# A change to a kernel

A Trainium2 kernel in Tile. Each change is traced through the code before it is run; then its result is given, and at the end why.

## The inputs

From the reference program:

~~~python
D_MODEL = 2048
BATCH = 1
SEQ = 256
DEPTH = 2
HEAD_DIM = 128
MIX_WIDTH = D_MODEL
A_HEADS = 4
A_NOPE = 128
A_ROPE = 64
A_V = 128
Q_LORA_RANK = 448
KV_LORA_RANK = 512
B_HEADS = 6
B_KV_HEADS = 2
B_GROUP = B_HEADS // B_KV_HEADS
GRID_W = 64
C_HEADS = 6
C_BRANCHES = ((128, 1), (512, 4), (2048, 16))
D_FF = 4 * D_MODEL
ROPE_THETA = 10000.0
Q_BLOCK = 128
EPS = 1e-6
NEG_INF = -1e30
IN_SIZES = (Q_LORA_RANK, KV_LORA_RANK, A_ROPE,
            B_HEADS * HEAD_DIM, B_KV_HEADS * HEAD_DIM, B_KV_HEADS * HEAD_DIM,
            C_HEADS * HEAD_DIM, C_HEADS * HEAD_DIM, C_HEADS * HEAD_DIM)
IN_WIDTH = sum(IN_SIZES)
OUT_SIZES = (A_HEADS * A_V, B_HEADS * HEAD_DIM, C_HEADS * HEAD_DIM)
kernel_name = "hymba_style_mla_gqa2d_dilated_encoder"
_drawn_inputs = setup_inputs
def setup_inputs(seed: int = 0) -> dict:
    key = jax.random.key(seed)
    ks = jax.random.split(key, 16)
    f32 = jnp.float32
    def nrm(k, shape, scale):
        return jax.random.normal(k, shape, f32) * scale
    def gain(k, shape):
        return 1.0 + 0.02 * jax.random.normal(k, shape, f32)
    return {
        "x": jax.random.normal(ks[0], (BATCH, SEQ, D_MODEL), f32),
        "ln1_g": gain(ks[1], (DEPTH, D_MODEL)),
        "w_in": nrm(ks[2], (DEPTH, D_MODEL, IN_WIDTH), D_MODEL ** -0.5),
        "g_q_a": gain(ks[3], (DEPTH, Q_LORA_RANK)),
        "w_uq": nrm(ks[4], (DEPTH, Q_LORA_RANK, A_HEADS * (A_NOPE + A_ROPE)), Q_LORA_RANK ** -0.5),
        "g_kv_a": gain(ks[5], (DEPTH, KV_LORA_RANK)),
        "w_ukv": nrm(ks[6], (DEPTH, KV_LORA_RANK, A_HEADS * (A_NOPE + A_V)), KV_LORA_RANK ** -0.5),
        "g_qn_b": gain(ks[7], (DEPTH, HEAD_DIM)),
        "g_kn_b": gain(ks[8], (DEPTH, HEAD_DIM)),
        "g_out": gain(ks[9], (DEPTH, MIX_WIDTH)),
        "w_out": nrm(ks[10], (DEPTH, MIX_WIDTH, D_MODEL), MIX_WIDTH ** -0.5),
        "ln2_g": gain(ks[11], (DEPTH, D_MODEL)),
        "w_ff1": nrm(ks[12], (DEPTH, D_MODEL, D_FF), D_MODEL ** -0.5),
        "w_ff2": nrm(ks[13], (DEPTH, D_FF, D_MODEL), D_FF ** -0.5),
        "ln_f_g": gain(ks[14], (D_MODEL,)),
    }
def setup_inputs(seed=0):
    import zlib
    import numpy as np
    out = dict(_drawn_inputs(seed))
    spreads = {}
    factors = {'g_q_a': 8.0,
     'g_kv_a': 4.593,
     'g_qn_b': 6.376,
     'g_kn_b': 6.73,
     'g_out': 2.99,
     'ln2_g': 3.117,
     'ln_f_g': 2.822}
    for name, (base, spread) in spreads.items():
        noise = np.random.default_rng([zlib.crc32(name.encode()), seed]).standard_normal(out[name].shape)
        drawn = base * np.exp(spread * noise) if base else spread * noise
        out[name] = __import__('jax').numpy.asarray(drawn.astype(out[name].dtype))
    for name, factor in factors.items():
        out[name] = (out[name] * factor).astype(out[name].dtype)
    return out
~~~

## The kernel

This version passes the check below.

~~~python
import math
from collections import defaultdict
from contextlib import ExitStack
import concourse.bass as bass
import concourse.tile as tile
from concourse import mybir
from concourse.masks import make_identity
from concourse._compat import with_exitstack
F32 = mybir.dt.float32
F32R = mybir.dt.float32r
AF = mybir.ActivationFunctionType
ALU = mybir.AluOpType
AX = mybir.AxisListType
PSUM = bass.MemoryType.PSUM
P = 128
T = 256
D = 2048
KT = 16
DEPTH = 2
EPS = 1e-6
NG = 58
HL_BUFS = 5
RAW_BUFS = 3
WARM = 12
def split_chunks(u, n):
    if u == 0:
        return [512, 512, 1024]
    return [n] if n <= 1024 else [n // 2, n // 2]
GROUP = {"s": 0, "a": 0, "b": 0, "u": 1, "v": 0, "c": 0, "o": 2, "p": 2, "w": 2, "f": 3, "g": 4}
NGROUP = 5
def layer_units():
    names = [f"s{c}" for c in range(4)] + [f"a{m}" for m in range(4, 8)]
    names += ["b0", "b1", "un", "b2", "b3", "ur", "b4", "b5", "uk", "b6", "b7", "uv"]
    names += [f"v{k}" for k in range(8)]
    names += [f"c{m}" for m in range(12)]
    names += [f"o{m}" for m in range(8)]
    names += [f"p{m}" for m in range(8, 16)]
    names += [f"w{j}" for j in range(4)]
    for q in range(4):
        names += [f"f{16 * q + m}" for m in range(16)]
        names += [f"g{16 * q + m}" for m in range(16)]
    cols = {"ur": 1024, "o": 1280, "w": 1536}
    return [(n, cols.get(n, cols.get(n[0], 2048))) for n in names]
UNITS = layer_units()
POS = {n: i for i, (n, _) in enumerate(UNITS)}
X2_ORDER = list(range(8, 16)) + list(range(8))
@with_exitstack
def kernel_body(
    ctx: ExitStack,
    tc: tile.TileContext,
    xin: bass.AP,
    ws: list,
    gains: bass.AP,
    tabs: bass.AP,
    out: bass.AP,
):
    nc = tc.nc
    pe, act, dve, pool, sp = nc.tensor, nc.scalar, nc.vector, nc.gpsimd, nc.sync
    ctx.enter_context(tc.manual_schedule())
    const = ctx.enter_context(tc.tile_pool(name="const", bufs=1))
    sb = ctx.enter_context(tc.tile_pool(name="sb", bufs=1))
    ps = ctx.enter_context(tc.tile_pool(name="ps", bufs=1, space=PSUM))
    uid = [0]
    def nm(s):
        uid[0] += 1
        return f"{s}_{uid[0]}"
    def ring(dt=F32):
        return sb.tile([P, 512], dt, tag="ring", name=nm("ring"), bufs=26)
    def hxt():
        return sb.tile([P, 512], F32R, tag="hx", name=nm("hx"), bufs=16)
    def t1k():
        return sb.tile([P, T], F32, tag="t", name=nm("t"), bufs=6)
    def z2():
        return sb.tile([P, 512], F32, tag="z2", name=nm("z2"), bufs=4)
    def stat(n):
        return sb.tile([P, n], F32, tag=f"st{n}", name=nm("st"), bufs=8)
    def accbank():
        return ps.tile([P, 512], F32, tag="acc", name=nm("acc"), bufs=4)
    def attbank():
        return ps.tile([P, 512], F32, tag="att", name=nm("att"), bufs=3)
    units = [(l,) + u for l in range(DEPTH) for u in UNITS]
    chunks = []
    unit_chunks = []
    off = defaultdict(int)
    unit_src = []
    for u, (l, name, n) in enumerate(units):
        ids = []
        g = l * NGROUP + GROUP[name[0]]
        unit_src.append((g, off[g], n))
        off[g] += P * n
        o = 0
        for c in split_chunks(u, n):
            ids.append(len(chunks))
            chunks.append((u, o, c))
            o += c
        unit_chunks.append(ids)
    raw_t, hi_t, lo_t = {}, {}, {}
    loaded = [0]
    splitted = [0]
    def load_part(u, c0, c1):
        g, o, n = unit_src[u]
        if c0 == 0:
            raw_t[u] = sb.tile([P, 2048], F32, tag="raw", name=nm("raw"), bufs=RAW_BUFS)
        src = ws[g][o:o + P * n].rearrange("(p n) -> p n", n=n)
        sp.dma_start(out=raw_t[u][:, c0:c1], in_=src[:, c0:c1])
    def load_to(u):
        while loaded[0] < min(u, len(units)):
            load_part(loaded[0], 0, unit_src[loaded[0]][2])
            loaded[0] += 1
    def split_to(c):
        while splitted[0] < min(c, len(chunks)):
            k = splitted[0]
            u, o, n = chunks[k]
            load_to(u + 1)
            t = raw_t[u][:, o:o + n]
            hi = sb.tile([P, 1024], F32R, tag="hi", name=nm("hi"), bufs=HL_BUFS)
            lo = sb.tile([P, 1024], F32R, tag="lo", name=nm("lo"), bufs=HL_BUFS)
            act.activation(out=hi[:, :n], in_=t, func=AF.Copy)
            dve.tensor_tensor(out=lo[:, :n], in0=t, in1=hi[:, :n].bitcast(F32), op=ALU.subtract)
            hi_t[k], lo_t[k] = hi, lo
            splitted[0] += 1
            if k == unit_chunks[u][-1]:
                load_to(u + 1 + RAW_BUFS)
    ones = const.tile([P, P], F32, name="ones")
    pool.memset(ones, 1.0)
    small = ps.tile([P, 512], F32, name="small")
    for _ in range(WARM):
        pe.matmul(small[:, :P], ones, ones, start=True, stop=True)
    g_sb = const.tile([P, 2 * NG + 16], F32, name="g_sb")
    act.dma_start(out=g_sb, in_=gains)
    warm = const.tile([P, 1], F32, name="warm")
    act.activation(out=warm, in_=ones[:, 0:1], func=AF.Exp)
    xt = [const.tile([P, 2 * T], F32, name=f"xt{g}") for g in range(8)]
    parts = [(0, 0, 512), (0, 512, 1024), (0, 1024, 2048), (1, 0, 1024), (1, 1024, 2048), (2, 0, 1024),
             (2, 1024, 2048)]
    for g in range(8):
        sp.dma_start(out=xt[g], in_=xin[g])
        if g == 0:
            load_part(*parts.pop(0))
        if parts:
            load_part(*parts.pop(0))
    loaded[0] = RAW_BUFS
    ones_r = const.tile([P, P], F32R, name="ones_r")
    pool.tensor_copy(out=ones_r, in_=ones)
    ident = const.tile([P, P], F32, name="ident")
    make_identity(nc, ident)
    nhalf = const.tile([P, 16], F32, name="nhalf")
    pool.memset(nhalf, -0.5)
    def xs(m):
        return xt[m // 2][:, (m % 2) * T:(m % 2 + 1) * T]
    def gcol(l, base, k):
        c = l * NG + base + k
        return g_sb[:, c:c + 1]
    G_LN1, G_LN2, G_OUT, G_QA, G_KVA, G_QN, G_KN = 0, 16, 32, 48, 52, 56, 57
    def scaled_split(dst, src, g):
        act.activation(out=dst[:, :T], in_=src, func=AF.Copy, scale=g)
        dve.scalar_tensor_tensor(out=dst[:, T:], in0=src, scalar=g, in1=dst[:, :T].bitcast(F32),
                                 op0=ALU.mult, op1=ALU.subtract)
    def new_acc():
        return sb.tile([P, T], F32, tag="sacc", name=nm("sacc"), bufs=3)
    def add_sq(acc, src, first, n=P):
        if first:
            pool.tensor_tensor(out=acc[:n], in0=src, in1=src, op=ALU.mult)
            return
        s = sb.tile([P, 512], F32, tag="sq", name=nm("sq"), bufs=2)
        pool.tensor_tensor(out=s[:n, :T], in0=src, in1=src, op=ALU.mult)
        pool.tensor_tensor(out=acc[:n], in0=acc[:n], in1=s[:n, :T], op=ALU.add)
    nsum = [0]
    def sums_tile():
        nsum[0] += 1
        c = 16 * (nsum[0] % 8)
        return small[:, c:c + 16]
    def token_sums(b, col, src):
        for tb in range(2):
            pe.matmul(b[:, col + tb:col + tb + 1], src[:, tb * P:(tb + 1) * P], ones[:, 0:1],
                      start=True, stop=True)
    def rsqrt_mean(sums, n, w):
        ms = stat(w)
        r = stat(w)
        dve.tensor_scalar(out=ms, in0=sums, scalar1=1.0 / n, scalar2=EPS, op0=ALU.mult, op1=ALU.add)
        pool.tensor_tensor(out=r, in0=ms, in1=nhalf[:, :w], op=ALU.pow)
        return r
    def bcast_diag(r):
        d = sb.tile([P, 512], F32R, tag="sq", name=nm("diag"), bufs=2)
        for i in range(2):
            dve.tensor_scalar(out=d[:, i * P:(i + 1) * P], in0=ident, scalar1=r[:, i:i + 1], scalar2=None,
                              op0=ALU.mult)
        for i in range(2):
            dve.scalar_tensor_tensor(out=d[:, T + i * P:T + (i + 1) * P], in0=ident, scalar=r[:, i:i + 1],
                                     in1=d[:, i * P:(i + 1) * P].bitcast(F32), op0=ALU.mult, op1=ALU.subtract)
        return d
    def bcast_mm(d, b=None):
        if b is None:
            b = small[:, T:]
        pe.matmul(b, ones_r, d[:, :T], start=True, stop=False)
        pe.matmul(b, ones_r, d[:, T:], start=False, stop=True)
        return b
    def bcast_copy(b):
        t = rb_tile()
        act.activation(out=t, in_=b, func=AF.Copy)
        return t
    def rb_tile():
        return sb.tile([P, T], F32, tag="rb", name=nm("rb"), bufs=2)
    def zevac(acc, dst):
        t = t1k()
        act.activation(out=t, in_=acc[:, T:], func=AF.Copy)
        dve.tensor_tensor(out=dst, in0=acc[:, :T], in1=t, op=ALU.add)
    def resid3(acc, m):
        t = t1k()
        act.activation(out=t, in_=acc[:, T:], func=AF.Copy)
        dve.tensor_tensor(out=xs(m), in0=acc[:, :T], in1=xs(m), op=ALU.add)
        pool.tensor_tensor(out=xs(m), in0=xs(m), in1=t, op=ALU.add)
    def resid(acc, m):
        dve.tensor_tensor(out=xs(m), in0=acc[:, :T], in1=xs(m), op=ALU.add)
        dve.tensor_tensor(out=xs(m), in0=acc[:, T:], in1=xs(m), op=ALU.add)
    sched = defaultdict(list)
    nslots = len(units)
    per_layer = nslots // DEPTH
    slot_pe = {}
    slot_ev = {}
    def wtile(i, t, w=P):
        o = t * w
        for c in unit_chunks[i]:
            n = chunks[c][2]
            if o < n:
                return hi_t[c][:, o:o + w], lo_t[c][:, o:o + w]
            o -= n
    def mm_tile(i, t0, srcs, acc):
        n = len(srcs)
        for k in range(n):
            h, lo = wtile(i, t0 + k)
            s = srcs[k]
            pe.matmul(acc, h, s, start=k == 0, stop=False)
            pe.matmul(acc[:, T:], lo, s[:, :T], start=False, stop=k == n - 1)
    def layer(l):
        base = l * per_layer
        st = layer_state[l]
        def at(name, pos, f, d=0):
            i = POS[name] if isinstance(name, str) else name
            sched[base + i + d, pos].append(f)
        def define(name, f, e):
            slot_pe[base + POS[name]], slot_ev[base + POS[name]] = f, e
        hx = st["hx"]
        def load_tables():
            st["ta"] = ring()
            act.dma_start(out=st["ta"], in_=tabs[0])
            st["tb"] = ring()
            act.dma_start(out=st["tb"], in_=tabs[1])
        def gain_tables():
            for k, gi in (("tbq", G_QN), ("tbk", G_KN)):
                t = ring()
                dve.tensor_scalar(out=t, in0=st["tb"], scalar1=gcol(l, gi, 0), scalar2=None, op0=ALU.mult)
                st[k] = t
        def rope32(z, tab):
            zc = z.rearrange("p (a t) -> p a t", t=T)
            t2 = z2()
            c = tab[:, 0:T].unsqueeze(1).to_broadcast([P, 2, T])
            s_ = tab[:, T:2 * T].unsqueeze(1).to_broadcast([P, 2, T])
            v2 = t2.rearrange("p (a t) -> p a t", t=T)
            for eng, d, s in ((dve, 96, 64), (pool, 0, 32), (pool, 32, 0), (pool, 64, 96)):
                eng.tensor_tensor(out=v2[d:d + 32], in0=zc[s:s + 32], in1=s_[s:s + 32], op=ALU.mult)
            pool.tensor_tensor(out=zc, in0=zc, in1=c, op=ALU.mult)
            return z, t2
        def rope_add(t1, t2):
            dve.tensor_tensor(out=t1, in0=t1, in1=t2, op=ALU.add)
            return t1
        def split_tile(z, eng):
            hi, lo = ring(F32R), ring(F32R)
            act.activation(out=hi, in_=z, func=AF.Copy)
            eng.tensor_tensor(out=lo, in0=z, in1=hi.bitcast(F32), op=ALU.subtract)
            return hi, lo
        def gemm_acc(name, t0, srcs, acc=None):
            if acc is None:
                acc = accbank()
            mm_tile(base + POS[name], t0, srcs, acc)
            return acc
        at("s1", "post", load_tables)
        at("s3", "post", gain_tables)
        def a_ev(m, acc):
            st["z", m] = t1k()
            zevac(acc, st["z", m])
        def a_hi(m):
            z = st["z", m]
            d = ring(F32R)
            st.setdefault("cq" if m < 4 else "ckv", []).append(d)
            g = gcol(l, G_QA, m) if m < 4 else gcol(l, G_KVA, m - 4)
            act.activation(out=d[:, :T], in_=z, func=AF.Copy, scale=g)
        def a_lo(m):
            z = st["z", m]
            d = st["cq"][m] if m < 4 else st["ckv"][m - 4]
            g = gcol(l, G_QA, m) if m < 4 else gcol(l, G_KVA, m - 4)
            dve.scalar_tensor_tensor(out=d[:, T:], in0=z, scalar=g, in1=d[:, :T].bitcast(F32),
                                     op0=ALU.mult, op1=ALU.subtract)
            if m == 3:
                st["kr"] = sb.tile([P, T], F32, tag="kr", name=nm("kr"), bufs=1)
                dve.tensor_copy(out=st["kr"][64:128], in_=z[64:128])
        def a_sq(m):
            z = st["z", m]
            if m % 4 == 0:
                st["accq" if m < 4 else "acckv"] = new_acc()
            if m == 3:
                add_sq(st["accq"], z[0:64], False, 64)
            else:
                add_sq(st["accq" if m < 4 else "acckv"], z, m % 4 == 0)
        for m in range(8):
            for f in (a_hi, a_lo, a_sq):
                at("s3" if m < 4 else f"a{m}", "post", lambda f=f, m=m: f(m), 1)
        def mk_s(c):
            def f():
                if c == 0:
                    st["accs"] = [accbank() for _ in range(4)]
                for k in range(4):
                    s = hx[4 * c + k]
                    for m in range(4):
                        h, lo = wtile(base + POS[f"s{c}"], 4 * k + m)
                        a = st["accs"][m]
                        pe.matmul(a, h, s, start=c + k == 0, stop=False)
                        pe.matmul(a[:, T:], lo, s[:, :T], start=False, stop=c + k == 6)
            def e():
                if c == 3:
                    for m in range(4):
                        a_ev(m, st["accs"][m])
            define(f"s{c}", f, e)
        def mk_a(m):
            def f():
                st["acc"] = gemm_acc(f"a{m}", 0, hx, attbank() if m < 6 else None)
            define(f"a{m}", f, lambda: a_ev(m, st["acc"]))
        for m in range(4):
            mk_s(m)
            mk_a(4 + m)
        def sums(key, *srcs):
            def f():
                b = st["sum_" + key] = sums_tile()
                for i, s in enumerate(srcs):
                    token_sums(b, 2 * i, s())
            return f
        def diag(key):
            def f():
                st["diag"] = bcast_diag(st[key])
            return f
        def bmm():
            st["bc"] = bcast_mm(st["diag"])
        def bcp(key):
            def f():
                st[key] = bcast_copy(st["bc"])
            return f
        def r1_fin():
            r1 = st["r1"] = rsqrt_mean(st["sum_x"][:, 0:2], D, 2)
            st["r1sq"], st["r1h"] = stat(2), stat(2)
            dve.tensor_tensor(out=st["r1sq"], in0=r1, in1=r1, op=ALU.mult)
            dve.tensor_scalar(out=st["r1h"], in0=r1, scalar1=1.0 / math.sqrt(128), scalar2=None, op0=ALU.mult)
        at("a6", "ext", sums("x", lambda: st["accx"]))
        at("a7", "pre", r1_fin)
        at("a7", "post", diag("r1"))
        at("a7", "ext", bmm)
        at("b0", "pre", bcp("r1b"))
        def kpe():
            z, ta = st["kr"], st["ta"]
            k = ring(F32R)
            t1, t2 = t1k(), t1k()
            pool.tensor_tensor(out=t1[64:128], in0=z[64:128], in1=ta[64:128, 0:T], op=ALU.mult)
            dve.tensor_tensor(out=t2[64:96], in0=z[96:128], in1=ta[96:128, T:], op=ALU.mult)
            dve.tensor_tensor(out=t2[96:128], in0=z[64:96], in1=ta[64:96, T:], op=ALU.mult)
            dve.tensor_tensor(out=t1[64:128], in0=t1[64:128], in1=t2[64:128], op=ALU.add)
            dve.tensor_tensor(out=t1[64:128], in0=t1[64:128], in1=st["r1b"][64:128], op=ALU.mult)
            dve.tensor_copy(out=t1[0:64], in_=t1[64:128])
            act.activation(out=k[:, :T], in_=t1, func=AF.Copy)
            dve.tensor_tensor(out=k[:, T:], in0=t1, in1=k[:, :T].bitcast(F32), op=ALU.subtract)
            st["kpe"] = k
        at("b0", "post", kpe)
        def rq_fin():
            b = st["sum_q"]
            t, r = stat(4), stat(4)
            dve.scalar_tensor_tensor(out=t[:, 0:2], in0=b[:, 0:2], scalar=1.0 / 448, in1=st["r1sq"],
                                     op0=ALU.mult, op1=ALU.mult)
            dve.scalar_tensor_tensor(out=t[:, 2:4], in0=b[:, 2:4], scalar=1.0 / 512, in1=st["r1sq"],
                                     op0=ALU.mult, op1=ALU.mult)
            dve.tensor_scalar(out=t, in0=t, scalar1=EPS, scalar2=None, op0=ALU.add)
            pool.tensor_tensor(out=r, in0=t, in1=nhalf[:, :4], op=ALU.pow)
            st["rq_r"] = r
        def rq_fin2():
            r = st["rq_r"]
            st["rqh"], st["rkv"] = stat(2), stat(2)
            dve.scalar_tensor_tensor(out=st["rqh"], in0=r[:, 0:2], scalar=1.0 / math.sqrt(192), in1=st["r1"],
                                     op0=ALU.mult, op1=ALU.mult)
            dve.tensor_tensor(out=st["rkv"], in0=r[:, 2:4], in1=st["r1"], op=ALU.mult)
        at("b0", "ext", sums("q", lambda: st["accq"], lambda: st["acckv"]))
        at("b1", "pre", rq_fin)
        at("b1", "post", rq_fin2)
        at("b1", "post", diag("rkv"))
        at("b1", "ext", bmm)
        at("un", "pre", bcp("rkvb"))
        def mk_b(m):
            def f():
                st["acc"] = gemm_acc(f"b{m}", 0, hx)
            def e():
                if m == 0:
                    st["bq"] = []
                    st["ssb"] = stat(16)
                if m % 2 == 0:
                    st["zb"] = z2()
                zevac(st["acc"], st["zb"][:, (m % 2) * T:(m % 2 + 1) * T])
            define(f"b{m}", f, e)
        for m in range(8):
            mk_b(m)
        def b_sq():
            s = st["sqb"] = sb.tile([P, 512], F32, tag="sq", name=nm("sq"), bufs=2)
            pool.tensor_tensor(out=s, in0=st["zb"], in1=st["zb"], op=ALU.mult)
        def b_rope(p):
            st["br", p] = rope32(st["zb"], st["tbq"] if p < 3 else st["tbk"])
        def b_rope2(p):
            z = rope_add(*st["br", p])
            if p < 3:
                st["bq"].append(split_tile(z, pool))
            else:
                st["zk"] = z
        def b_sum_copy(p):
            dve.tensor_copy(out=st["ssb"][:, 4 * p:4 * p + 4], in_=st["sum_b"][:, 0:4])
        for p, name in enumerate(("un", "ur", "uk", "uv")):
            at(name, "pre", b_sq)
            at(name, "mid", lambda p=p: b_rope(p))
            at(name, "pre", lambda p=p: b_rope2(p), 2)
            at(name, "ext", sums("b", lambda: st["sqb"], lambda: st["sqb"][:, T:]))
            at(name, "pre", lambda p=p: b_sum_copy(p), 1)
        def rb_fin():
            ssv = st["ssb"].rearrange("p (h t) -> p h t", t=2)
            t, r = stat(16), stat(16)
            tv = t.rearrange("p (h t) -> p h t", t=2)
            r1sq = st["r1sq"].unsqueeze(1).to_broadcast([P, 8, 2])
            dve.scalar_tensor_tensor(out=tv, in0=ssv, scalar=1.0 / 128, in1=r1sq, op0=ALU.mult, op1=ALU.mult)
            dve.tensor_scalar(out=t, in0=t, scalar1=EPS, scalar2=None, op0=ALU.add)
            pool.tensor_tensor(out=r, in0=t, in1=nhalf[:, :16], op=ALU.pow)
            st["rb_r"] = r
        def rb_fin2():
            rv = st["rb_r"].rearrange("p (h t) -> p h t", t=2)
            r1 = st["r1"].unsqueeze(1)
            rs = st["rbh"] = stat(16)
            rsv = rs.rearrange("p (h t) -> p h t", t=2)
            dve.scalar_tensor_tensor(out=rsv[:, 0:6], in0=rv[:, 0:6], scalar=1.0 / math.sqrt(128),
                                     in1=r1.to_broadcast([P, 6, 2]), op0=ALU.mult, op1=ALU.mult)
            dve.tensor_tensor(out=rsv[:, 6:8], in0=rv[:, 6:8], in1=r1.to_broadcast([P, 2, 2]), op=ALU.mult)
            st["rk0"], st["rk1"] = rs[:, 12:14], rs[:, 14:16]
        def kb_diag():
            st["kd"] = [bcast_diag(st["rk0"]), bcast_diag(st["rk1"])]
        def kb_mm():
            b = st["kb"] = attbank()
            for j in range(2):
                bcast_mm(st["kd"][j], b[:, j * T:(j + 1) * T])
        def kb_scale():
            dve.tensor_tensor(out=st["zk"], in0=st["kb"], in1=st["zk"], op=ALU.mult)
            st["bq"].append(split_tile(st["zk"], dve))
        at("v0", "pre", rb_fin)
        at("v1", "post", rb_fin2)
        at("v1", "post", kb_diag)
        at("v1", "ext", kb_mm)
        at("v2", "pre", kb_scale)
        def un_pe():
            st["accs"] = [gemm_acc("un", 4 * h, st["cq"]) for h in range(4)]
        def un_ev(j):
            d = st["zq", j] = sb.tile([P, 512], F32, tag="pp", name=nm("zq"), bufs=5)
            for k in range(2):
                zevac(st["accs"][2 * j + k], d[:, k * T:(k + 1) * T])
        def un_split(j):
            st.setdefault("qn", []).append(split_tile(st["zq", j], pool))
        def ur_pe():
            st["accs"] = [gemm_acc("ur", 4 * j, st["cq"]) for j in range(2)]
        def ur_ev():
            st["zr"] = z2()
            for k in range(2):
                zevac(st["accs"][k], st["zr"][:, k * T:(k + 1) * T])
        def ur_rope():
            st["qrr"] = rope32(st["zr"], st["ta"])
        def ur_rope2():
            st["qr"] = split_tile(rope_add(*st["qrr"]), dve)
        def uk_pe():
            st["accs"] = [gemm_acc("uk", 4 * h, st["ckv"]) for h in range(4)]
        def uk_ev(j):
            d = st["zq", j] = sb.tile([P, 512], F32, tag="pp", name=nm("zq"), bufs=5)
            for k in range(2):
                s = d[:, k * T:(k + 1) * T]
                zevac(st["accs"][2 * j + k], s)
                pool.tensor_tensor(out=s, in0=s, in1=st["rkvb"], op=ALU.mult)
        def uk_split(j):
            st.setdefault("kn", []).append(split_tile(st["zq", j], pool))
        def v_mm(name, srcs, k0, kt):
            for k in range(4):
                h, lo = wtile(base + POS[name], k, 512)
                s = srcs[k0 + k]
                first, last = k0 + k == 0, k0 + k == kt - 1
                for tb in range(2):
                    a = st["accv"][tb]
                    sh = s[:, tb * P:(tb + 1) * P]
                    sl = s[:, T + tb * P:T + (tb + 1) * P]
                    pe.matmul(a, sh, h, start=first, stop=False)
                    pe.matmul(a, sh, lo, start=False, stop=False)
                    pe.matmul(a, sl, h, start=False, stop=last)
        def v_ev(scale):
            vs = [(ring(F32R), ring(F32R)) for _ in range(2)]
            for tb in range(2):
                act.activation(out=vs[tb][0], in_=st["accv"][tb], func=AF.Copy, scale=scale[:, tb:tb + 1])
            for tb in range(2):
                dve.scalar_tensor_tensor(out=vs[tb][1], in0=st["accv"][tb], scalar=scale[:, tb:tb + 1],
                                         in1=vs[tb][0].bitcast(F32), op0=ALU.mult, op1=ALU.subtract)
            return vs
        def uv_pe():
            st["accv"] = [accbank(), accbank()]
            v_mm("uv", st["ckv"], 0, 4)
        def uv_ev():
            st["va"] = v_ev(st["rkv"])
        define("un", un_pe, lambda: un_ev(1))
        at("un", "post", lambda: un_ev(0))
        for j in range(2):
            at("b2", "mid", lambda j=j: un_split(j))
            at("b6", "mid", lambda j=j: uk_split(j))
        define("ur", ur_pe, ur_ev)
        define("uk", uk_pe, lambda: uk_ev(1))
        at("uk", "post", lambda: uk_ev(0))
        define("uv", uv_pe, uv_ev)
        at("b5", "mid", ur_rope)
        at("b6", "pre", ur_rope2)
        def mk_v(k):
            def f():
                if k % 4 == 0:
                    st["accv"] = [accbank(), accbank()]
                v_mm(f"v{k}", hx, (k % 4) * 4, 16)
            def e():
                if k % 4 == 3:
                    st.setdefault("v", []).append(v_ev(st["r1"]))
            define(f"v{k}", f, e)
        for k in range(8):
            mk_v(k)
        def c_tables():
            src = ring()
            act.dma_start(out=src, in_=tabs[2])
            st["tc"] = src
            st["mask"] = ring()
            act.dma_start(out=st["mask"], in_=tabs[3])
        def c_tables2():
            st["cc"], st["sc"] = ring(), ring()
            for t, o in ((st["cc"], 0), (st["sc"], T)):
                src = st["tc"][:, o:o + T]
                dve.tensor_copy(out=t[:, :T], in_=src)
                dve.tensor_tensor(out=t[:, T:], in0=src, in1=st["r1b"], op=ALU.mult)
        at("uv", "post", c_tables)
        at("v2", "post", c_tables2)
        def mk_c(m):
            def f():
                st["acc"] = gemm_acc(f"c{m}", 0, hx)
            def e():
                if m == 0:
                    st["cqk"] = []
                if m % 2 == 0:
                    st["zc"] = z2()
                zevac(st["acc"], st["zc"][:, (m % 2) * T:(m % 2 + 1) * T])
            define(f"c{m}", f, e)
        def c_rope():
            z = st["zc"]
            t2 = z2()
            for d, s in ((0, 64), (64, 0)):
                pool.tensor_tensor(out=t2[d:d + 64], in0=z[s:s + 64], in1=st["sc"][s:s + 64], op=ALU.mult)
            pool.tensor_tensor(out=z, in0=z, in1=st["cc"], op=ALU.mult)
            st["crr"] = z, t2
        def c_rope2():
            st["crr"] = rope_add(*st["crr"])
        def c_rope3():
            st["cqk"].append(split_tile(st["crr"], pool))
        for m in range(12):
            mk_c(m)
        for h in range(6):
            at(POS["c0"] + 2 * h + 2, "pre", c_rope)
            at(POS["c0"] + 2 * h + 2, "post", c_rope2)
            at(POS["c0"] + 2 * h + 3, "pre", c_rope3)
        def mm3(o, a, b, asl, bsl, start, stop):
            pe.matmul(o, a[0][asl], b[0][bsl], start=start, stop=False)
            pe.matmul(o, a[0][asl], b[1][bsl], start=False, stop=False)
            pe.matmul(o, a[1][asl], b[0][bsl], start=False, stop=stop)
        def s_mm(g, h, hs):
            b = hs["s"] = attbank()
            every = slice(None)
            for tb in range(2):
                o = b[:, tb * T:(tb + 1) * T]
                def cols(c0, n=P):
                    return slice(c0, c0 + n)
                if g == "A":
                    c0 = (h % 2) * T
                    r = slice((h % 2) * 64, (h % 2) * 64 + 64)
                    kp = st["kpe"]
                    mm3(o, st["qn"][h // 2], st["kn"][h // 2], (every, cols(c0 + tb * P)), (every, cols(c0, T)),
                        True, False)
                    mm3(o, st["qr"], (kp[:, :T], kp[:, T:]), (r, cols((h // 2) * T + tb * P)), (r, cols(0, T)),
                        False, True)
                elif g == "B":
                    mm3(o, st["bq"][h // 2], st["bq"][3], (every, cols((h % 2) * T + tb * P)),
                        (every, cols((h // 3) * T, T)), True, True)
                else:
                    mm3(o, st["cqk"][h], st["cqk"][h], (every, cols(tb * P)), (every, cols(T, T)), True, True)
        def s_max(g, h, hs):
            p = hs["p"] = sb.tile([P, 512], F32, tag="pp", name=nm("p"), bufs=5)
            b = hs["s"]
            mx, nb = stat(2), stat(2)
            pv, bv = p.rearrange("p (a t) -> p a t", t=T), b.rearrange("p (a t) -> p a t", t=T)
            if g == "C":
                for tb in range(2):
                    dve.scalar_tensor_tensor(out=pv[:, tb], in0=bv[:, tb], scalar=st["r1h"][:, tb:tb + 1],
                                             in1=st["mask"][:, tb * T:(tb + 1) * T], op0=ALU.mult, op1=ALU.add)
                dve.tensor_reduce(out=mx, in_=pv, axis=AX.X, op=ALU.max)
                dve.tensor_scalar(out=nb, in0=mx, scalar1=-1.0, scalar2=None, op0=ALU.mult)
                hs["sc"], hs["src"] = None, p
            else:
                sc = st["rqh"] if g == "A" else st["rbh"][:, 2 * h:2 * h + 2]
                dve.tensor_reduce(out=mx, in_=bv, axis=AX.X, op=ALU.max)
                dve.scalar_tensor_tensor(out=nb, in0=mx, scalar=-1.0, in1=sc, op0=ALU.mult, op1=ALU.mult)
                hs["sc"], hs["src"] = sc, b
            hs["nb"] = nb
        def s_exp(hs):
            den = hs["den"] = stat(2)
            sc = hs["sc"]
            for tb in range(2):
                act.activation(out=hs["p"][:, tb * T:(tb + 1) * T], in_=hs["src"][:, tb * T:(tb + 1) * T],
                               func=AF.Exp, bias=hs["nb"][:, tb:tb + 1],
                               scale=1.0 if sc is None else sc[:, tb:tb + 1], accum_out=den[:, tb:tb + 1])
        def s_norm(hs):
            rec = stat(2)
            dve.reciprocal(out=rec, in_=hs["den"])
            for tb in range(2):
                o = hs["p"][:, tb * T:(tb + 1) * T]
                dve.tensor_scalar(out=o, in0=o, scalar1=rec[:, tb:tb + 1], scalar2=None, op0=ALU.mult)
        def transp(hs):
            b = hs["tb"] = attbank()
            p = hs["p"]
            for kb in range(2):
                for tb in range(2):
                    pe.transpose(b[:, kb * T + tb * P:kb * T + (tb + 1) * P],
                                 p[:, tb * T + kb * P:tb * T + (kb + 1) * P], ident)
        def t_copy(hs):
            hi, lo = hs["pt"] = [sb.tile([P, 512], F32R, tag="pp", name=nm("pt"), bufs=5) for _ in range(2)]
            act.activation(out=hi, in_=hs["tb"], func=AF.Copy)
            dve.tensor_tensor(out=lo, in0=hs["tb"], in1=hi.bitcast(F32), op=ALU.subtract)
        def pv_mm(g, h, hs):
            b = hs["pv"] = attbank()
            every = slice(None)
            for kb in range(2):
                if g == "A":
                    v, c = st["va"][kb], h
                elif g == "B":
                    v, c = st["v"][0][kb], h // 3
                else:
                    v, c = st["v"][(2 + h) // 4][kb], (2 + h) % 4
                mm3(b[:, :T], v, hs["pt"], (every, slice(c * P, (c + 1) * P)), (every, slice(kb * T, (kb + 1) * T)),
                    kb == 0, kb == 1)
        def o_ev(g, h, hs):
            o = sb.tile([P, T], F32, tag="o", name=nm("o"), bufs=6)
            act.activation(out=o, in_=hs["pv"][:, :T], func=AF.Copy)
            if h == 0:
                st["o" + g] = []
                st["acc" + g] = new_acc()
            add_sq(st["acc" + g], o, h == 0)
            st["o" + g].append(o)
        heads = [("A", h, POS["b7"] + h) for h in range(4)]
        heads += [("B", h, POS["v2"] + h) for h in range(6)]
        heads += [("C", h, POS["c3"] + 2 * h) for h in range(6)]
        for (g, h, s) in heads:
            hs = {}
            at(s + 2, "ext", lambda g=g, h=h, hs=hs: pv_mm(g, h, hs))
            at(s + 1, "ext", lambda hs=hs: transp(hs))
            at(s, "ext", lambda g=g, h=h, hs=hs: s_mm(g, h, hs))
            at(s + 3, "pre", lambda g=g, h=h, hs=hs: o_ev(g, h, hs))
            at(s + 2, "pre", lambda hs=hs: t_copy(hs))
            at(s + 1, "pre", lambda g=g, h=h, hs=hs: s_max(g, h, hs))
            at(s + 1, "mid", lambda hs=hs: s_exp(hs))
            at(s + 1, "mid", lambda hs=hs: s_norm(hs))
        def grp_fin(g, n):
            st["r" + g] = rsqrt_mean(st["sum_" + g][:, 0:2], n, 2)
        def grp_mix(g, h, kt):
            o = st["o" + g][h]
            dve.scalar_tensor_tensor(out=o, in0=o, scalar=gcol(l, G_OUT, kt), in1=st["rb" + g], op0=ALU.mult,
                                     op1=ALU.mult)
            d = ring(F32R)
            act.activation(out=d[:, :T], in_=o, func=AF.Copy)
            pool.tensor_tensor(out=d[:, T:], in0=o, in1=d[:, :T].bitcast(F32), op=ALU.subtract)
            st.setdefault("mixed", {})[kt] = d
        for (g, name, n, k0, per) in (("A", "v4", 4, 0, 2), ("B", "c3", 6, 4, 2), ("C", "o4", 6, 10, 3)):
            s = POS[name]
            at(s, "ext", sums(g, lambda g=g: st["acc" + g]))
            at(s + 1, "pre", lambda g=g, n=n: grp_fin(g, n * P))
            at(s + 1, "post", diag("r" + g))
            at(s + 1, "ext", bmm)
            at(s + 2, "pre", bcp("rb" + g))
            for h in range(n):
                at(s + 2 + h // per, "post", lambda g=g, h=h, kt=k0 + h: grp_mix(g, h, kt))
        def x_hi(m, nst, gbase, nl):
            if gbase is None:
                return
            d = hxt()
            act.activation(out=d[:, :T], in_=xs(m), func=AF.Copy, scale=gcol(nl, gbase, m))
            nst["hx"].append(d)
        def x_lo(m, nst, gbase, nl):
            if gbase is None:
                return
            d = nst["hx"][m if gbase == G_LN1 else X2_ORDER.index(m)]
            dve.scalar_tensor_tensor(out=d[:, T:], in0=xs(m), scalar=gcol(nl, gbase, m),
                                     in1=d[:, :T].bitcast(F32), op0=ALU.mult, op1=ALU.subtract)
        def x_sq(m, first, nst, gbase):
            if first:
                nst["accx"] = new_acc()
            s = nst["accx"] if first else sb.tile([P, 512], F32, tag="sq", name=nm("sq"), bufs=2)
            act.activation(out=s[:, :T], in_=xs(m), func=AF.Square)
            if gbase is None and m == KT - 1:
                nst["sq"] = s
            elif not first:
                pool.tensor_tensor(out=nst["accx"], in0=nst["accx"], in1=s[:, :T], op=ALU.add)
            if gbase is None:
                c = DEPTH * NG + m
                dve.tensor_scalar(out=xs(m), in0=xs(m), scalar1=g_sb[:, c:c + 1], scalar2=None, op0=ALU.mult)
        def next_x(name, ms, first, nst, gbase, nl):
            if name is None:
                for m in ms:
                    x_hi(m, nst, gbase, nl)
                for m in ms:
                    x_lo(m, nst, gbase, nl)
                for m in ms:
                    x_sq(m, False, nst, gbase)
                return
            for m in ms:
                at(name, "post", lambda m=m: x_hi(m, nst, gbase, nl), 1)
                at(name, "post", lambda m=m: x_lo(m, nst, gbase, nl), 1)
                at(name, "post", lambda m=m: x_sq(m, first, nst, gbase), 1)
        st2 = {"hx": []}
        def mk_o(m):
            def f():
                st["acc"] = gemm_acc(f"o{m}", 0, [st["mixed"][k] for k in range(10)])
            define(f"o{m}", f, lambda: resid(st["acc"], m))
        def mk_p(m):
            def f():
                st["acc"] = gemm_acc(f"p{m}", 0, [st["mixed"][k] for k in range(16)])
            define(f"p{m}", f, lambda: resid3(st["acc"], m))
            next_x(f"p{m}", [m], m == 8, st2, G_LN2, l)
        def mk_w(j):
            def f():
                st["accs"] = [gemm_acc(f"w{j}", 6 * k, [st["mixed"][10 + c] for c in range(6)]) for k in range(2)]
            def e():
                for k in range(2):
                    (resid if j == 3 else resid3)(st["accs"][k], 2 * j + k)
                if j == 3:
                    next_x(None, [6, 7], False, st2, G_LN2, l)
            define(f"w{j}", f, e)
            if j < 3:
                next_x(f"w{j}", [2 * j, 2 * j + 1], False, st2, G_LN2, l)
        for m in range(8):
            mk_o(m)
        for m in range(8, 16):
            mk_p(m)
        for j in range(4):
            mk_w(j)
        def mk_f(i):
            m = i % 16
            def f():
                st2["acc", m] = gemm_acc(f"f{i}", 0, st2["hx"])
            def ev():
                acc = st2.pop(("acc", m))
                if m == 0:
                    st2["u"] = []
                z = t1k()
                zevac(acc, z)
                dve.scalar_tensor_tensor(out=z, in0=z, scalar=0.0, in1=st2["r2b"], op0=ALU.max, op1=ALU.mult)
                d = ring(F32R)
                act.activation(out=d[:, :T], in_=z, func=AF.Square)
                pool.tensor_tensor(out=z, in0=z, in1=z, op=ALU.mult)
                dve.tensor_tensor(out=d[:, T:], in0=z, in1=d[:, :T].bitcast(F32), op=ALU.subtract)
                st2["u"].append(d)
            if i < 2:
                define(f"f{i}", f, lambda: None)
                at("f2", "post", ev)
            else:
                define(f"f{i}", f, ev)
        def r2_sum():
            st2["sum"] = sums_tile()
            token_sums(st2["sum"], 0, st2["accx"])
        def r2_fin():
            st["r2"] = rsqrt_mean(st2["sum"][:, 0:2], D, 2)
        def r2_cp():
            st2["r2b"] = bcast_copy(st["bc"])
        at("f0", "ext", r2_sum)
        at("f1", "pre", r2_fin)
        at("f1", "post", diag("r2"))
        at("f1", "ext", bmm)
        at("f2", "pre", r2_cp)
        def mk_g(i):
            q, m = divmod(i, 16)
            def f():
                st["acc"] = gemm_acc(f"g{i}", 0, st2["u"])
            nxt = (layer_state[l + 1], G_LN1, l + 1) if l + 1 < DEPTH else (final_state, None, None)
            def e():
                resid(st["acc"], m)
                if i == 63:
                    next_x(None, [m], False, *nxt)
            define(f"g{i}", f, e)
            if 48 <= i < 63:
                next_x(f"g{i}", [m], m == 0, *nxt)
        for i in range(64):
            mk_f(i)
            mk_g(i)
    layer_state = [{"hx": []} for _ in range(DEPTH)]
    final_state = {}
    for l in range(DEPTH):
        layer(l)
    st0 = layer_state[0]
    st0["accx"] = new_acc()
    def first_x(m):
        d = hxt()
        scaled_split(d, xs(m), gcol(0, G_LN1, m))
        st0["hx"].append(d)
        add_sq(st0["accx"], xs(m), m == 0)
    for m in range(8):
        first_x(m)
        if m % 2:
            split_to((m + 1) // 2 + 1)
    for i, m0 in ((0, 8), (1, 12)):
        for m in range(m0, m0 + 4):
            sched[i, "pre" if m < m0 + 2 else "mid"].append(lambda m=m: first_x(m))
    def run(i, pos):
        for f in sched.pop((i, pos), ()):
            f()
    for i in range(nslots):
        slot_pe[i]()
        run(i, "pre")
        target = unit_chunks[i][0] + HL_BUFS + (2 if i == 0 else 0)
        if i + 1 < nslots:
            target = max(target, unit_chunks[i + 1][-1] + 1)
        split_to(min(target, splitted[0] + 1))
        run(i, "mid")
        split_to(target)
        run(i, "post")
        slot_ev[i]()
        run(i, "ext")
    assert not sched
    b = sums_tile()
    for tb in range(2):
        for k, src in enumerate((final_state["accx"], final_state["sq"])):
            pe.matmul(b[:, tb:tb + 1], src[:, tb * P:(tb + 1) * P], ones[:, 0:1], start=k == 0, stop=k == 1)
    r = rsqrt_mean(b[:, 0:2], D, 2)
    rps = bcast_mm(bcast_diag(r))
    for j in (0, 6, 1, 2, 7, 3, 4, 5):
        if j == 6:
            rsb = bcast_copy(rps)
        vv = xt[j].rearrange("p (a t) -> p a t", t=T)
        if j >= 6:
            pool.tensor_tensor(out=vv, in0=vv, in1=rsb.unsqueeze(1).to_broadcast([P, 2, T]), op=ALU.mult)
        else:
            dve.tensor_tensor(out=vv, in0=vv, in1=rps.unsqueeze(1).to_broadcast([P, 2, T]), op=ALU.mult)
        q = act if j % 2 else sp
        q.dma_start(out=out[j], in_=xt[j])
def _tables():
    import numpy as np
    def inv(dim):
        e = -np.arange(0, dim, 2, dtype=np.float32) / np.float32(dim)
        return np.power(10000.0, e.astype(np.float64)).astype(np.float32)
    pos = np.arange(T, dtype=np.float32)
    row = np.repeat(np.arange(T // 64, dtype=np.float32), 64)
    col = np.tile(np.arange(64, dtype=np.float32), T // 64)
    p = np.arange(P)
    def cs(ang, second):
        a = ang.astype(np.float64)
        s = np.sin(a)
        s[second] = -s[second]
        return np.concatenate([np.cos(a), s], axis=1).astype(np.float32)
    i64 = inv(64)[p % 32][:, None]
    ta = cs(i64 * pos[None, :], p % 64 >= 32)
    tb = cs(i64 * np.where((p < 64)[:, None], row[None, :], col[None, :]).astype(np.float32), p % 64 >= 32)
    tcc = cs(inv(128)[p % 64][:, None] * pos[None, :], p >= 64)
    i = np.arange(T)[:, None]
    j = np.arange(T)[None, :]
    d = j - i
    cnt = np.zeros((T, T))
    for w, dil in ((128, 1), (512, 4), (2048, 16)):
        cnt += (d % dil == 0) & (np.abs(d) // dil <= w // (2 * dil))
    mk = np.where(cnt > 0, np.log(np.maximum(cnt, 1)), -1e30).astype(np.float32)
    mk = np.concatenate([mk[:P], mk[P:]], axis=1)
    return np.ascontiguousarray(np.stack([ta, tb, tcc, mk]))
def _weights(inp):
    import numpy as np
    parts = [[] for _ in range(DEPTH * NGROUP)]
    def mcols(w, starts, kt):
        blk = [w[:, s:s + P].reshape(kt, P, P).transpose(1, 0, 2).reshape(P, kt * P) for s in starts]
        return np.concatenate(blk, axis=1)
    def put_in(g, a):
        parts[g].append(np.ascontiguousarray(a).reshape(-1))
    for l in range(DEPTH):
        win, wuq, wukv = inp["w_in"][l], inp["w_uq"][l], inp["w_ukv"][l]
        wo, f1, f2 = inp["w_out"][l], inp["w_ff1"][l], inp["w_ff2"][l]
        first = np.concatenate([win[:, :448], win[:, 960:1024]], axis=1)
        b_cols = [1024 + P * i for i in range(6)] + [1792, 1920]
        c_cols = [s for h in range(6) for s in (2304 + P * h, 3072 + P * h)]
        vcat = np.concatenate([win[:, 2048:2304], win[:, 3840:4608]], axis=1)
        uq = np.concatenate([wuq, np.zeros((64, wuq.shape[1]), wuq.dtype)], axis=0)
        uqr = np.concatenate([uq[:, h * 192 + 128:h * 192 + 192] for h in range(4)], axis=1)
        uv = np.concatenate([wukv[:, h * 256 + 128:h * 256 + 256] for h in range(4)], axis=1)
        f1p = f1.reshape(KT, P, -1)[X2_ORDER].reshape(D, -1)
        for name, n in UNITS:
            kind = name[0]
            i = int(name[1:]) if kind != "u" else 0
            def put(a, g=l * NGROUP + GROUP[kind]):
                put_in(g, a)
            if kind == "s":
                put(first[i * 512:(i + 1) * 512].reshape(4, P, 512).transpose(1, 0, 2).reshape(P, 2048))
            elif kind == "a":
                put(mcols(win, [448 + P * (i - 4)], 16))
            elif kind == "b":
                put(mcols(win, [b_cols[i]], 16))
            elif kind == "c":
                put(mcols(win, [c_cols[i]], 16))
            elif name == "un":
                put(mcols(uq, [h * 192 for h in range(4)], 4))
            elif name == "ur":
                put(mcols(uqr, [0, P], 4))
            elif name == "uk":
                put(mcols(wukv, [h * 256 for h in range(4)], 4))
            elif name == "uv":
                put(uv.reshape(4, P, 512).transpose(1, 0, 2).reshape(P, 2048))
            elif kind == "v":
                blk = vcat[(i % 4) * 512:(i % 4 + 1) * 512, (i // 4) * 512:(i // 4 + 1) * 512]
                put(blk.reshape(4, P, 512).transpose(1, 0, 2).reshape(P, 2048))
            elif kind == "o":
                put(mcols(wo[:1280], [P * i], 10))
            elif kind == "p":
                put(mcols(wo, [P * i], 16))
            elif kind == "w":
                put(mcols(wo[1280:], [2 * P * i, 2 * P * i + P], 6))
            elif kind == "f":
                put(mcols(f1p, [P * i], 16))
            elif kind == "g":
                q, m = divmod(i, 16)
                put(mcols(f2[q * D:(q + 1) * D], [P * m], 16))
    return [np.concatenate(p) for p in parts]
def _gains(inp):
    import numpy as np
    cols = []
    for l in range(DEPTH):
        cols += [inp["ln1_g"][l].reshape(16, P).T, inp["ln2_g"][l].reshape(16, P).T,
                 inp["g_out"][l].reshape(16, P).T]
        qa = inp["g_q_a"][l]
        cols.append(np.concatenate([qa, np.zeros(64, qa.dtype)]).reshape(4, P).T)
        cols.append(inp["g_kv_a"][l].reshape(4, P).T)
        cols += [inp["g_qn_b"][l].reshape(P, 1), inp["g_kn_b"][l].reshape(P, 1)]
    cols.append(inp["ln_f_g"].reshape(16, P).T)
    return np.ascontiguousarray(np.concatenate(cols, axis=1))
def kernel(**inputs):
    import numpy as np
    import concourse.bacc as bacc
    from concourse.bass_utils import run_bass_kernel_spmd
    inp = {k: np.asarray(v) for k, v in inputs.items()}
    x = inp["x"][0]
    arrays = {
        "xin": np.ascontiguousarray(x.T.reshape(8, 2, P, T).transpose(0, 2, 1, 3).reshape(8, P, 2 * T)),
        "gains": _gains(inp),
        "tabs": _tables(),
    }
    for i, w in enumerate(_weights(inp)):
        arrays[f"w{i}"] = w
    nc = bacc.Bacc("TRN2", target_bir_lowering=False, num_devices=1)
    a = {n: nc.dram_tensor(f"in_{n}_dram", v.shape, mybir.dt.from_np(v.dtype), kind="ExternalInput").ap()
         for n, v in arrays.items()}
    o = nc.dram_tensor("out_0_dram", (8, P, 2 * T), F32, kind="ExternalOutput").ap()
    ws = [a[f"w{i}"] for i in range(DEPTH * NGROUP)]
    with tile.TileContext(nc) as tc:
        kernel_body(tc, a["xin"], ws, a["gains"], a["tabs"], o)
    r = run_bass_kernel_spmd(nc, [{f"in_{n}_dram": v for n, v in arrays.items()}], core_ids=[0])
    o = r.results[0]["out_0_dram"].reshape(8, P, 2, T).transpose(3, 0, 2, 1).reshape(1, T, D)
    return np.ascontiguousarray(o)
~~~

## The check

Each version is built for the chip and then run in the instruction-level simulator with its race detector on. The run must end, and the outputs must be finite and agree with the reference within bounds. A version can fail by a data race, a semaphore race, a deadlock, NaN or inf, wrong values, a read of memory that it has not written, or a refusal by the build. The simulator fills memory that was never written with NaN and refuses most reads of bytes that still belong to an earlier tile. Tile gives a tile its slot at its first write; tiles of one tag take their slots in the order in which the code first writes them, while other ready work may be reordered; a deadlock over slots is found when the kernel is built.

## Change 1, to the kernel above

~~~diff
--- before.py
+++ after.py
@@ -351,9 +351,9 @@
             dve.tensor_scalar(out=st["r1h"], in0=r1, scalar1=1.0 / math.sqrt(128), scalar2=None, op0=ALU.mult)
         at("a6", "ext", sums("x", lambda: st["accx"]))
         at("a7", "pre", r1_fin)
-        at("a7", "post", diag("r1"))
-        at("a7", "ext", bmm)
-        at("b0", "pre", bcp("r1b"))
+        at("b0", "pre", diag("r1"))
+        at("b0", "ext", bmm)
+        at("b1", "pre", bcp("r1b"))
         def kpe():
             z, ta = st["kr"], st["ta"]
             k = ring(F32R)
@@ -367,7 +367,7 @@
             act.activation(out=k[:, :T], in_=t1, func=AF.Copy)
             dve.tensor_tensor(out=k[:, T:], in0=t1, in1=k[:, :T].bitcast(F32), op=ALU.subtract)
             st["kpe"] = k
-        at("b0", "post", kpe)
+        at("b1", "post", kpe)
         def rq_fin():
             b = st["sum_q"]
             t, r = stat(4), stat(4)
@@ -387,9 +387,9 @@
         at("b0", "ext", sums("q", lambda: st["accq"], lambda: st["acckv"]))
         at("b1", "pre", rq_fin)
         at("b1", "post", rq_fin2)
-        at("b1", "post", diag("rkv"))
-        at("b1", "ext", bmm)
-        at("un", "pre", bcp("rkvb"))
+        at("un", "pre", diag("rkv"))
+        at("un", "ext", bmm)
+        at("b2", "pre", bcp("rkvb"))
         def mk_b(m):
             def f():
                 st["acc"] = gemm_acc(f"b{m}", 0, hx)
@@ -450,8 +450,8 @@
             dve.tensor_tensor(out=st["zk"], in0=st["kb"], in1=st["zk"], op=ALU.mult)
             st["bq"].append(split_tile(st["zk"], dve))
         at("v0", "pre", rb_fin)
-        at("v1", "post", rb_fin2)
-        at("v1", "post", kb_diag)
+        at("v1", "pre", rb_fin2)
+        at("v1", "mid", kb_diag)
         at("v1", "ext", kb_mm)
         at("v2", "pre", kb_scale)
         def un_pe():
@@ -679,15 +679,16 @@
             act.activation(out=d[:, :T], in_=o, func=AF.Copy)
             pool.tensor_tensor(out=d[:, T:], in0=o, in1=d[:, :T].bitcast(F32), op=ALU.subtract)
             st.setdefault("mixed", {})[kt] = d
-        for (g, name, n, k0, per) in (("A", "v4", 4, 0, 2), ("B", "c3", 6, 4, 2), ("C", "o4", 6, 10, 3)):
+        for (g, name, n, k0, per) in (("A", "v4", 4, 0, 2), ("B", "c2", 6, 4, 2), ("C", "o4", 6, 10, 3)):
             s = POS[name]
             at(s, "ext", sums(g, lambda g=g: st["acc" + g]))
             at(s + 1, "pre", lambda g=g, n=n: grp_fin(g, n * P))
-            at(s + 1, "post", diag("r" + g))
-            at(s + 1, "ext", bmm)
-            at(s + 2, "pre", bcp("rb" + g))
+            d = 1 if g == "B" else 0
+            at(s + 1 + d, "pre" if d else "post", diag("r" + g))
+            at(s + 1 + d, "ext", bmm)
+            at(s + 2 + d, "pre", bcp("rb" + g))
             for h in range(n):
-                at(s + 2 + h // per, "post", lambda g=g, h=h, kt=k0 + h: grp_mix(g, h, kt))
+                at(s + 2 + d + h // per, "post", lambda g=g, h=h, kt=k0 + h: grp_mix(g, h, kt))
         def x_hi(m, nst, gbase, nl):
             if gbase is None:
                 return
~~~

### Trace

1. Hunks, in order.
 - Hunk 1: `diag("r1")` moves from a7 post to b0 pre, its `bmm` from a7 ext to b0 ext, `bcp("r1b")` from b0 pre to b1 pre. Touches tag `sq` (2 slots), `small[:, T:]`, tag `rb` (2 slots).
 - Hunk 2: `kpe` moves from b0 post to b1 post. Touches `kr`, tag `t`, tag `ring`, reads `r1b`.
 - Hunk 3: `diag("rkv")` to un pre, `bmm` to un ext, `bcp("rkvb")` to b2 pre. Same tags.
 - Hunk 4: `rb_fin2` to v1 pre, `kb_diag` to v1 mid. Tags `st16`, `sq`.
 - Hunk 5: group B starts at c2 instead of c3, with a one-slot gap `d` before its diag. Touches `small`, `st2`, `sq`, `rb`, and a new local `d`.

2. Slot numbers within a layer: a7=7, b0=8, b1=9, un=10, b2=11, b3=12, ur=13, uk=16, b6=17, b7=18, uv=19, v0=20, v1=21, v2=22, v7=27, c0=28, c2=30, c4=32, c5=33. Each slot emits `slot_pe`, pre, one split, mid, splits, post, `slot_ev`, ext. Callbacks in one list run in registration order.

3. Hunk 1, producers. `r1_fin` stays at a7 pre and sets `st["r1"]`; diag at b0 pre follows. At b0 ext the list is `bmm` then `sums("q", ...)`, because `bmm` is registered first. `st["diag"]` still holds r1's diag: the next diag is at un pre. At b1 pre the list is `bcp("r1b")` then `rq_fin`; `st["bc"]` comes from b0 ext. Producers all precede readers.

4. Hunk 1, `sq` slots. Does another allocation fall between diag (b0 pre) and its read (b0 ext)? Yes: `a_sq(7)` is scheduled at a7+1 post, that is b0 post, and calls `add_sq` with first false, so it takes a `sq` tile. Live then: d and s, two of two. The s tile is read by pool at once, and nothing more takes `sq` before b0 ext: `b_sq` first runs at un pre. Before d, the last users were `a_sq(5)` and `a_sq(6)` (b-side pool work at a6 and a7 post), already emitted. The order d, s is an allocation with no cycle: s needs the slot of a pool temporary whose read precedes it on pool. Closed.

5. Does `sums("q")` after `bmm` spoil the broadcast before it is copied? `bcast_mm` writes `small[:, T:]`, columns 256 to 511; `sums_tile` gives columns below 128. `token_sums` uses `start=True`, which by the Trainium skill's PSUM page clears the written bits of the bank, not data. The broadcast's pair (`start=True`, then `start=False`) is already issued back to back on TensorE, whose matmuls that page has landing in issue order. The 256 broadcast columns survive. Closed.

6. A new neighbourhood: at b1 pre ScalarE reads `small[:, T:]` in `bcp`, while VectorE's `rq_fin` reads `b[:, 0:2]` of the same bank. The PSUM page counts read against read by two engines as a collision. Are they ordered? Both are views of the one tile `small`, and Tile serializes any same-bank pair of two engines within a tensor. The tail of the kernel has the same need: `rsb = bcast_copy(rps)` sits between VectorE reads of `rps`, all in `small`. So a semaphore orders the copy before `rq_fin`. No cycle arises: the copy waits on `bmm` and on the `sums("q")` matmuls after it in b0 ext, all emitted earlier, and `rq_fin` follows them. The same pairing at b2 pre, `bcp("rkvb")` and then `b_sum_copy(0)`, closes identically.

7. Hunk 2. `kpe` at b1 post reads `r1b`, written at b1 pre. `kr` has been written since `a_lo(3)` at a4 post; bufs=1 and the next `kr` is a layer later. `ta` was loaded at s1. Tag `t` (6): at b1 post z7 is already dead (`a_sq(7)` at b0 post), so demand is lower than at b0. Tag `ring`: `k` now comes one slot after `a_hi(7)`, and no other ring tile is taken between. Live then are ta, tb, tbq, tbk, 8 cq/ckv and k = 13 of 26. The first reader of `kpe` is `s_mm("A", 0)` at b7 ext, much later. Closed.

8. Hunk 3. `rq_fin2` stays at b1 post and writes `rkv`; diag at un pre follows it. At un pre the order is diag, then `b_sq` (registered later), so d and sqb take both `sq` slots; the earlier holders (r1's diag, read at b0 ext, and `a_sq(7)`'s s) are finished. Un ext runs `bmm`, then `sums("b", ...)` over sqb. Nothing in un mid or post takes `sq` (`b_rope` uses `z2`, `un_ev` uses `pp` and `t`). The next is ur pre, with both free. `rkvb` at b2 pre precedes its only readers, `uk_ev` at uk (16).

9. Tag `rb`, two slots: r1b (b1, last read in `c_tables2` at v2 post), rkvb (b2, last read at uk), then rbA at v6 pre. Two live, then one is free before the third. rbB arrives at c5 pre, when r1b and rkvb are both dead. Closed.

10. Hunk 4. `rb_fin` at v0 pre runs after `b_sum_copy(3)` (uv+1 = v0 pre, registered earlier) and sets `rb_r`. `rb_fin2` at v1 pre reads it, and `kb_diag` at v1 mid reads `rk0`, `rk1`. It takes both `sq` slots until `kb_mm` at v1 ext. Is any `sq` taken between? `o_ev("A", 0)` is at b7+3 = v1 pre, with h==0, so `add_sq` takes none, and it is before mid anyway. `o_ev("A", 1)`, which does take one, is at v2 pre, after `kb_mm`. The holders before are the uk and uv sqb, read at uk ext and uv ext. `rbh` is first used at v3. Closed.

11. Hunk 5. Is accB complete at c2 ext? B's last head is h=5, s = v2+5 = v7; `o_ev` is at s+3 = 30 = c2 pre, and its pool add is emitted before c2 ext. Yes, with no slot to spare. `grp_fin` at c3 pre reads `sum_B`; no other `sums_tile` intervenes and the sequence of the eight column groups is unchanged.

12. Diag at s+2 = c4 pre, `bmm` c4 ext, `bcp` s+3 = c5 pre, `grp_mix` at s+3+h//2 = c5, c6, c7 post. The first mix therefore reads `rbB` one position after the copy. The old numbers were also c5, c6, c7, so the `ring` demand for mixed tiles does not move. In c4, `s_max("C", 0)` takes two `st2` tiles while rB is live; with r1h, that leaves ample room in 8. No other `sq` is taken in c4, since `o_ev("C", 1)` comes at c8 and `o_ev("C", 0)` at c6. `st["diag"]` and `st["bc"]` are not rewritten by A (v5) or C (o5) in that window.

13. Local `d` in `layer`: does a closure read it? `a_hi`, `a_lo`, `grp_mix`, `x_hi`, `x_lo`, `ev`, `rope32`, `c_rope`, `un_ev` and `uk_ev` assign their own `d`, and `at` has its own parameter. The loop's uses are evaluated immediately. For A and C, d=0 gives the former "post", s+1, s+2 positions. Closed.

14. Slip in step 4: the pool temporaries named there belong to the a units, not to "b-side" work; the conclusion stands. Both layers share these positions, and no operand changes its engine or shape.

15. Weighing: the edits defer or advance links of chains whose order is kept. The riskiest new access is the ScalarE copy of `small[:, T:]` at b1 pre beside the VectorE read of sums in the same bank, closed by Tile's same-bank ordering in one tensor. The tightest point is accB at c2, closed by `at(s + 3, "pre", ...)` before c2 ext. No fault was found, so the forecast is that it passes.

Verdict before the run: it passes the check (chance of passing: 94 in 100).

### Result

The version passed the check.

## Why change 1 passed

A near version deadlocked:

~~~text
DeadlockException: Deadlock detected!
Tile o_428_2038 (needed by I-2039, InstActivation from kernel.py::653) is waiting for a slot of tag 'o' of pool 'sb' (bufs=6); all of that tag's slots are held by o_310_1541, o_332_1640, o_351_1720, o_374_1804, o_391_1880, o_410_1957.
Tile raw_438_2058 (needed by I-2059, InstDMACopy from kernel.py::105) is waiting for a slot of tag 'raw' of pool 'sb' (bufs=3); all of that tag's slots are held by raw_383_1822, raw_402_1901, raw_420_1980.
If the tiles on a line above must be live at the same time, raise bufs= for their tag or give some of them another tag.
  line 966, in kernel: with tile.TileContext(nc) as tc:
~~~

From that version to this one:

~~~diff
--- before.py
+++ after.py
@@ -684,5 +684,5 @@
             at(s, "ext", sums(g, lambda g=g: st["acc" + g]))
             at(s + 1, "pre", lambda g=g, n=n: grp_fin(g, n * P))
-            d = 0 if g == "C" else 1
+            d = 1 if g == "B" else 0
             at(s + 1 + d, "pre" if d else "post", diag("r" + g))
             at(s + 1 + d, "ext", bmm)
~~~

The tightest place is tag `o` (`bufs=6`). Group A takes four tiles at v1 to v4 pre and group B one per slot from v5 pre. B's third tile, at v7 pre, is therefore the seventh and needs A's first back. That tile's last access is `grp_mix` for A's head 0. With `d = 1 if g == "B" else 0`, A keeps `d` = 0: diag at v5 post, `bcp` at v6 pre, mixes at v6 and v7 post. The v6 mix precedes v7 pre.

The near line, `d = 0 if g == "C" else 1`, gives A one slot more, so its first mix falls at v7 post, after the `o_ev` at v7 pre that needs the slot. The message fits: `o_428_2038`, wanted by an Activation, waits on six `o` tiles, likely A's four and B's first two. The `raw` wait is likely a consequence: the weight-split copies sit behind that activation in ScalarE's order.

B keeps its old mix slots, c5 to c7, because start c2 offsets `d` = 1. Its first mix at c5 post precedes C's first `o_ev` at c6 pre. The rule comes from the code's first-write order, `bufs=6` and `tc.manual_schedule()`, which makes each engine issue its instructions in the order written; the message shows its breach.

On a chip. No chip run of this version is shown, and a pass in the simulator leaves that open.

The trace in hindsight. The forecast was right, but no step counted tag `o`, where the near version broke. The decisive facts stand unapplied in steps 12 and 13: B's mixes stay at c5, c6, c7, and "For A and C, d=0 gives the former" positions.

Step 7 is false in "ta, tb, tbq, tbk, 8 cq/ckv and k = 13": `tb` was last read by `gain_tables` at s3 post, so 12 are live.

Step 12 is false in "one position after the copy": `bcp` is at c5 pre and the mix at c5 post, two positions on, with mid between.

Step 15 ranks the `small` bank as riskiest; its ordering rests on Tile, and the pass agrees in the simulator only. The pass also settles the `sq` and `rb` slot counts.

To carry over. When a change delays the step that last reads tiles of a shared tag, count that tag's first writes from every group against `bufs`, and check that each last read is emitted before the write that reuses its slot, or at least does not stand behind that write, directly or through what it reads, in an engine's written order.
